# A change to a kernel

A Trainium2 kernel in raw Bass. Each change is traced through the code before it is run; then its result is given, and at the end why.

## The inputs

From the reference program:

~~~python
D_MODEL = 1024
BATCH = 1
SEQ = 512
DEPTH = 2
GLA_HEADS = 4
GLA_DK = 64
GLA_DV = 128
GLA_GATE_RANK = 16
GLA_GATE_TAU = 16.0
GLA_CHUNK = 64
ATT_HEADS = 8
ATT_HD = 64
DILATED_BRANCHES = ((128, 1), (512, 4), (2048, 16))
GLA_QK_W = GLA_HEADS * GLA_DK
GLA_V_W = GLA_HEADS * GLA_DV
ATT_W = ATT_HEADS * ATT_HD
AB_IN_W = 2 * GLA_QK_W + 2 * GLA_V_W + GLA_GATE_RANK + 3 * ATT_W
AB_OUT_W = GLA_V_W + ATT_W
D_RNN = 1024
RNN_BLOCKS = 8
RNN_BLOCK_W = D_RNN // RNN_BLOCKS
CONV_W = 4
LRU_C = 8.0
PEER_HEADS = 8
PEER_NKEYS = 128
PEER_EXPERTS = PEER_NKEYS * PEER_NKEYS
PEER_DQ = 256
PEER_TOPK = 16
PEER_BLOCK = 128
NORM_EPS = 1e-6
N_EVEN = (DEPTH + 1) // 2
N_ODD = DEPTH // 2
kernel_name = "hybrid_gla_dilated_rglru_peer"
_drawn_inputs = setup_inputs
def setup_inputs(seed: int = 0) -> dict:
    key = jax.random.key(seed)
    ks = jax.random.split(key, 24)
    nrm = jax.random.normal
    D = D_MODEL
    lru_u = jax.random.uniform(ks[14], (N_ODD, D_RNN), minval=0.9, maxval=0.999)
    lru_a = lru_u ** (1.0 / LRU_C)
    return {
        "x": nrm(ks[0], (BATCH, SEQ, D), jnp.float32),
        "mix_norm": 1.0 + 0.02 * nrm(ks[1], (DEPTH, D)),
        "ffn_norm": 1.0 + 0.02 * nrm(ks[2], (DEPTH, D)),
        "ab_w_in": nrm(ks[3], (N_EVEN, D, AB_IN_W)) * D ** -0.5,
        "gla_w_alpha": nrm(ks[4], (N_EVEN, GLA_GATE_RANK, GLA_QK_W)) * GLA_GATE_RANK ** -0.5,
        "gla_b_alpha": 0.1 * nrm(ks[5], (N_EVEN, GLA_QK_W)),
        "gla_head_gain": 1.0 + 0.02 * nrm(ks[6], (N_EVEN, GLA_V_W)),
        "ab_w_out": nrm(ks[7], (N_EVEN, AB_OUT_W, D)) * AB_OUT_W ** -0.5,
        "c_w_in": nrm(ks[8], (N_ODD, D, 2 * D_RNN)) * D ** -0.5,
        "c_conv_w": nrm(ks[9], (N_ODD, CONV_W, D_RNN)) * CONV_W ** -0.5,
        "c_conv_b": 0.02 * nrm(ks[10], (N_ODD, D_RNN)),
        "c_w_rgate": nrm(ks[11], (N_ODD, RNN_BLOCKS, RNN_BLOCK_W, RNN_BLOCK_W)) * RNN_BLOCK_W ** -0.5,
        "c_b_rgate": 0.02 * nrm(ks[12], (N_ODD, D_RNN)),
        "c_w_igate": nrm(ks[13], (N_ODD, RNN_BLOCKS, RNN_BLOCK_W, RNN_BLOCK_W)) * RNN_BLOCK_W ** -0.5,
        "c_b_igate": 0.02 * nrm(ks[15], (N_ODD, D_RNN)),
        "c_lambda": jnp.log(lru_a) - jnp.log1p(-lru_a),
        "c_w_out": nrm(ks[16], (N_ODD, D_RNN, D)) * D_RNN ** -0.5,
        "peer_w_query": nrm(ks[17], (DEPTH, D, PEER_HEADS * PEER_DQ)) * D ** -0.5,
        "peer_sub_keys": nrm(ks[18], (DEPTH, PEER_HEADS, 2, PEER_NKEYS, PEER_DQ // 2)) * (PEER_DQ // 2) ** -0.5,
        "peer_u": nrm(ks[19], (DEPTH, PEER_EXPERTS, D)) * D ** -0.5,
        "peer_v": nrm(ks[20], (DEPTH, PEER_EXPERTS, D)) * (PEER_HEADS * PEER_TOPK) ** -0.5,
        "final_norm": 1.0 + 0.02 * nrm(ks[21], (D,)),
    }
def setup_inputs(seed=0):
    import zlib
    import numpy as np
    out = dict(_drawn_inputs(seed))
    spreads = {}
    factors = {'ffn_norm': 6.536,
     'gla_b_alpha': 2.842,
     'gla_head_gain': 5.704,
     'c_b_rgate': 64.0,
     'c_b_igate': 39.407,
     'final_norm': 7.54}
    for name, (base, spread) in spreads.items():
        noise = np.random.default_rng([zlib.crc32(name.encode()), seed]).standard_normal(out[name].shape)
        drawn = base * np.exp(spread * noise) if base else spread * noise
        out[name] = __import__('jax').numpy.asarray(drawn.astype(out[name].dtype))
    for name, factor in factors.items():
        out[name] = (out[name] * factor).astype(out[name].dtype)
    return out
~~~

## The kernel

This version passes the check below. Parts that the changes do not touch are left out, as marked.

~~~python
import math
from contextlib import ExitStack
import numpy as np
import concourse.bass as bass
from concourse import mybir
F32 = mybir.dt.float32
I32 = mybir.dt.int32
U32 = mybir.dt.uint32
ALU = mybir.AluOpType
ACT = mybir.ActivationFunctionType
AX = mybir.AxisListType
P = 128
D = 1024
KD = D // P
T = 512
NT = T // P
EPS = 1e-6
BC = 256
GH, GDK, GDV, GRANK, GCHUNK = 4, 64, 128, 16, 64
GPAIRS = GH * GDK // P
GV_W = GH * GDV
# ... lines 22 to 27 left out
PH, PK, NKEYS = 8, 16, 128
HK = PH * PK
# ... lines 30 to 33 left out
NEG = -3.0e38
# ... lines 35 to 48 left out
    def sb(self, name, shape, dt=F32):
        return self.stack.enter_context(self.nc.sbuf_tensor(f"{self.name}_{name}", shape, dt))
    def at(self, name, place, shape, dt=F32):
# ... lines 52 to 54 left out
    def sem(self, name):
        return self.nc.alloc_semaphore(f"{self.name}_{name}")
# ... lines 57 to 59 left out
BUFS = 7
DIAGS = 3
HALF = T // 2
# ... lines 63 to 66 left out
    def part(self, name, first, shape, dt=F32):
        assert first + math.prod(shape[1:]) <= self.words, (name, first, shape)
        return self.s.at(name, self.base + first * 4, shape, dt)
    def sb(self, name, shape, dt=F32):
        first = self.next
        self.next = first + -(-math.prod(shape[1:]) // 8) * 8
        return self.part(name, first, shape, dt)
class Choice:
    PAIRS = PH // 2
    def __init__(self, nc, s, consts, scores, room):
        self.nc, self.iota, self.scores = nc, consts["iota"], scores
        self.work = room.sb("work", [P, 2, NKEYS])
        self.cv, self.ci = (room.sb(f"cand_{x}", [P, 2, NCAND]) for x in ("sum", "id"))
        self.at = room.sb("cand_at", [P, NCAND])
        at_pick = room.next
        self.pick = [room.sb(f"pick{k}", [P, PK, NCAND]) for k in range(2)]
        self.topf = room.part("topf", at_pick, [P, 4, PK])
        self.spare = room.part("cand_left", at_pick + PK * NCAND, [P, 2, NCAND])
        self.top = room.sb("top", [P, 2 * PH, PK])
        self.topi = room.sb("topi", [P, 2 * PH, PK], U32)
        self.best = room.sb("best", [P, PH, PK])
        self.posi = room.sb("posi", [P, 2, PK], U32)
        self.posf = room.sb("posf", [P, 2, PK])
        self.idf = room.sb("idf", [P, 2 * PK])
        self.idi = room.sb("idi", [P, 2, HK], I32)
        self.gate = room.sb("gate", [P, 2, HK])
# ... lines 93 to 100 stand in the diff
        dve.wait_ge(self.chain, self.links)
        self.nc.vector.memset(self.tick[:], 0.0)
    def best_of(self, dve, lists):
        nc, low, high = self.nc, slice(0, 8), slice(8, 16)
        for values, _, best, _ in lists:
            last = nc.vector.max(best[:, low], values)
        self.link(dve, last)
        for values, copy, best, _ in lists:
            last = nc.vector.match_replace(copy, best[:, low], values, NEG)
        for values, copy, best, at in lists:
            last = nc.vector.max_index(at[:, low], best[:, low], values)
        self.link(dve, last)
        for _, copy, best, _ in lists:
            last = nc.vector.max(best[:, high], copy)
        self.link(dve, last)
        for _, copy, best, at in lists:
            last = nc.vector.max_index(at[:, high], best[:, high], copy)
        self.link(dve, last)
    def positions(self):
# ... lines 120 to 159 stand in the diff
    def exponentials(self, act, p, g):
        act.wait_ge(self.diff, p * self.PAIRS + g + 1)
        heads = self.best[:, 2 * g:2 * g + 2]
        self.nc.scalar.activation(heads, heads, ACT.Exp).then_inc(self.exped, 1)
    def gates(self, dve, p, g):
        nc, heads = self.nc, slice(2 * g, 2 * g + 2)
        dve.wait_ge(self.exped, p * self.PAIRS + g + 1)
# ... lines 167 to 184 left out
class Experts:
    def __init__(self, nc, s, choice, A, consts, bank, resid, scale, gain_rows, ring, room):
        self.nc, self.choice, self.ident, self.ps, self.resid, self.scale = nc, choice, consts["ident"], bank, resid, scale
        self.uv, self.gain, self.ring = (A["uv0"], A["uv1"]), gain_rows, ring
        self.bufs = len(ring)
        self.hid = room.sb("hid", [P, HK])
        self.act_out = room.sb("act_out", [P, HK])
# ... lines 192 to 204 stand in the diff
                nc.gpsimd.indirect_dma_start(self.ring[n % self.bufs], None, self.uv[p // NT],
                                             bass.IndirectOffsetOnAxis(self.choice.idi[:, p % 2, k:k + 1], 0)).then_inc(
                                                 self.landed[n % self.bufs], 16)
    def row_inputs(self, dve, p):
        c = p % NT
        dve.wait_ge(self.gain_in, 16 if p < NT else 48)
        if p:
            dve.wait_ge(self.dotted, p * HK)
        self.nc.vector.scalar_tensor_tensor(self.ps[:, 6:8], self.resid[:, c].rearrange("p (a d) -> p a d", a=2), self.scale(p),
                                            self.gain[p // NT].rearrange("p (a d) -> p a d", a=2), ALU.mult, ALU.mult).then_inc(self.x_there, 1)
        dve.wait_ge(self.x_there, p + 1)
    def dot(self, dve, p, k):
# ... lines 217 to 219 left out
        self.nc.vector.tensor_tensor_reduce(out=row, in0=row, in1=self.ps[:, 6:8], scale=1.0, scalar=0.0, op0=ALU.mult, op1=ALU.add,
                                            accum_out=self.hid[:, k:k + 1]).then_inc(self.dotted, 1)
# ... lines 222 to 224 left out
    def place(self, dve, p, k):
        n = p * HK + k
        dve.wait_ge(self.gelued, n + 1)
        if k % (2 * PK) == 0:
            dve.wait_ge(self.choice.gated, p * self.choice.PAIRS + k // (2 * PK) + 1)
        if n >= DIAGS:
            dve.wait_ge(self.v_done, n - DIAGS + 1)
        self.nc.vector.tensor_scalar(self.diagonal[:, n % DIAGS], self.ident[:], self.act_out[:, k:k + 1],
                                     self.choice.gate[:, p % 2, k:k + 1], ALU.mult, ALU.mult).then_inc(self.placed, 1)
    def add(self, dve, p):
        dve.wait_ge(self.v_done, (p + 1) * HK)
# ... lines 236 to 241 stand in the diff
            pe.wait_ge(self.added, p)
        pe.wait_ge(self.placed, n + 1)
        wide = T if k == 0 else BC
        for a in range(D // wide):
# ... lines 246 to 251 stand in the diff
        self.nc, self.bufs, self.ps = nc, bufs, bank
        self.count = len(bufs)
        self.used, self.taken = s.sem("w_used"), s.sem("w_taken")
        self.loaded = [s.sem(f"w_loaded{k}") for k in range(self.count)]
    def load(self, sp, b, src):
        if b >= self.count:
            sp.wait_ge(self.used, b - self.count + 1)
        sp.dma_start(self.bufs[b % self.count], src).then_inc(self.loaded[b % self.count], 16)
    PIECES = 2 * KD
    def product(self, pe, b, xT, by_row, pieces=range(PIECES)):
        nc = self.nc
        w = self.bufs[b % self.count].rearrange("p (k c) -> p k c", k=KD)
        for n in pieces:
            a, d = divmod(n, KD)
            out, cols = self.ps[:, b % 2, a * HALF:(a + 1) * HALF], slice(a * P, (a + 1) * P)
# ... lines 267 to 280 left out
        self.nc, self.resid, self.gains, self.ident, self.ps = nc, resid, gains, ident, bank
        self.ss, self.ms, self.root, self.rs = (s.sb(f"n_{x}", [P, 8, 2]) for x in ("ss", "ms", "root", "rs"))
        self.squared, self.mean, self.rooted, self.scaled, self.normed, self.turned, self.x_there = (
            s.sem(f"n_{x}") for x in ("squared", "mean", "rooted", "scaled", "normed", "turned", "x_there"))
# ... lines 285 to 302 left out
    def mean_dve(self, dve, n):
        dve.wait_ge(self.squared, 2 * n + 2)
        self.nc.vector.tensor_scalar(self.ms[:, n], self.ss[:, n], 1.0 / D, EPS, ALU.mult, ALU.add).then_inc(self.mean, 1)
# ... lines 306 to 324 left out
class Tail:
    def __init__(self, nc, s, A, layer, out_blocks, firsts, weights, norms, bank, resid, scores, keys, q, rows, xT, choice):
        self.nc, self.layer, self.firsts, self.w, self.norms, self.ps, self.resid = nc, layer, firsts, weights, norms, bank, resid
        self.out_blocks, self.query_blocks, self.keys_dram = out_blocks, A["w_query"][layer], A["keysT"][layer]
        self.scores, self.keys, self.q, self.rows, self.xT, self.choice = scores, keys, q, rows, xT, choice
# ... lines 330 to 352 left out
    def act_scores(self, act, hf, i):
        m = hf * PH + i
        act.wait_ge(self.s_done, m + 1)
        if i == 0 and self.layer:
            act.wait_ge(self.choice.chosen, (2 * hf + 2) * self.choice.PAIRS)
        if i == 0:
            act.wait_ge(self.norms.scaled, self.n(hf) + 1)
        for t in range(2):
            last = self.nc.scalar.activation(self.scores[:, 2 * hf + t, 2 * i:2 * i + 2].rearrange("p o c -> p (o c)"),
                                             self.ps[:, 2 + m % 2, t * 2 * NKEYS:(t + 1) * 2 * NKEYS], ACT.Copy,
                                             scale=self.norms.rs[:, self.n(hf), t:t + 1])
        last.then_inc(self.s_taken, 1)
# ... lines 365 to 377 left out
    def pe_turn(self, pe, hf, i):
        pe.wait_ge(self.w.taken, self.firsts[hf] + i + 1)
        self.norms.turn_sums(pe, self.n(hf), i)
    def pe_query(self, pe, hf, i):
        if i == 0:
            pe.wait_ge(self.norms.x_there, KD * (self.n(hf) + 1))
# ... lines 384 to 395 stand in the diff
        pe.wait_ge(self.w.taken, self.firsts[hf] + 4 + i + 1)
        if m == 0:
# ... lines 398 to 406 left out
class First:
# ... lines 408 to 411 left out
    A_BANK, KV_BANK, O_BANK = ((2, 3), (2, 3)), ((5, 6), (2, 3)), ((4, 7), (2, 3))
    BIASES = (0, 0, 0, 2, 3, 4, 6, 7, 8, 8, 8, 8)
    def __init__(self, nc, s, A, weights, norms, bank, resid, ident, place, own, rows):
        self.nc, self.A, self.w, self.norms, self.ps, self.resid, self.ident = nc, A, weights, norms, bank, resid, ident
        self.mixed = rows, own("mixed", 0, [P, 2, D])[0]
# ... lines 417 to 419 left out
        self.gg = place("gla_gate", 4096, [P, 2, GV_W])
# ... lines 421 to 429 left out
        self.head_gain = place("head_gain", 15872, [P, GV_W])
        self.w_rank = place("w_rank", 16384, [P, KD, GRANK])
        self.b_alpha = place("b_alpha", 16512, [P, GPAIRS])
        M = GPAIRS
        self.rows = own("rows", 0, [P, 2, D])
        self.zt, self.e, self.ln, self.b, self.qd, self.ki, self.ke = (own(f"gla_{x}", 512 * k, [P, M, HALF]) for k, x in enumerate((
            "z", "e", "ln", "b", "qd", "ki", "ke")))
        self.sg = own("gla_sg", 1024, [P, 2, GV_W])
        self.keN = own("gla_k_rows", 3584, [P, 2, M, P])
        self.sq = own("gla_sq", 2048, [P, 2, GV_W])
        self.sc, self.pr, self.pT, self.bias = (own(f"att_{x}", 1024 * k, [P, 2, T])[1] for k, x in enumerate(("s", "p", "pT", "bias")))
        self.mixT = own("mixT", 0, [P, KD, HALF])
        self.ss, self.root = s.sb("gla_ss", [P, 2, GH]), s.sb("gla_root", [P, 2, GH])
        self.mx, self.nb, self.den, self.rden = (s.sb(f"att_{x}", [P, 2 * 2 * AH]) for x in ("mx", "nb", "den", "rden"))
        names = ("consts ranked glr z_done zb absd ed lnd scand expd ended eke_d ke_there k_turned rows_there dec_there a_done masked kv_done "
# ... lines 445 to 454 left out
    def link(self, dve, ins):
        self.links += 1
        ins.then_inc(self.chain, 1)
        dve.wait_ge(self.chain, self.links)
    def sp_constants(self, sp):
        A = self.A
        for dst, src in ((self.scan_mask[:], A["scan_mask"].partition_broadcast(P)), (self.causal[:], A["causal"]), (self.w_alpha[:], A["w_alpha"]),
                         (self.head_gain[:], A["head_gain"].partition_broadcast(P)), (self.w_rank[:], A["w_glr"]), (self.b_alpha[:], A["b_alpha"])):
# ... lines 463 to 465 left out
    def until(self, g, kind):
        return self.FIRST[g] + (kind - 6 * g) % self.IN + 1
# ... lines 468 to 524 left out
    def gla_out_pe(self, pe, g, t):
        if t == 0:
            pe.wait_ge(self.states, g + 1)
        pe.wait_ge(self.masked, 2 * g + t + 1)
        if t:
            pe.wait_ge(self.o_taken, 2 * g + t)
        for h in range(GH):
            m, hh = h // 2, h % 2
            r, cols, o = slice(GDK * hh, GDK * hh + GDK), slice(m * GDV, (m + 1) * GDV), self.O_BANK[g][hh]
            last = self.nc.tensor.matmul(self.ps[:, o, cols], self.att[:, t, h], self.gv[:, t, h * GDV:(h + 1) * GDV], start=True, stop=False)
            for c in (2 * t, 2 * t + 1):
                half = GCHUNK * (c % 2)
                last = self.nc.tensor.matmul(self.ps[half:half + GCHUNK, o, cols], self.qd[g][r, m, c * GCHUNK:(c + 1) * GCHUNK],
                                             self.state[r, m, c], start=False, stop=True)
        last.then_inc(self.o_done, 1)
# ... lines 540 to 547 left out
    def att_pe(self, pe, g, u):
# ... lines 549 to 569 left out
        if u >= 2:
# ... lines 571 to 576 left out
                                        self.av[:, k, h * AHD:(h + 1) * AHD], start=k == 0, stop=k == t)
# ... lines 578 to 585 stand in the diff
            if d % 2 == 1:
                last.then_inc(self.m_turned, 1)
    def out_wait_pe(self, pe, g):
        pe.wait_ge(self.m_there, 4 * (g + 1))
    def in_act(self, act, g, i):
# ... lines 591 to 593 left out
        heads, cols = slice(2 * (kind // 3), 2 * (kind // 3) + 2), slice((kind % 2) * HALF, (kind % 2 + 1) * HALF)
        dst = (self.aq[:, heads] if kind in (0, 3) else self.ak[:, heads, g * HALF:(g + 1) * HALF] if kind in (1, 4) else
# ... lines 596 to 609 left out
    def gla_decays_act(self, act, g):
        nc = self.nc
        act.wait_ge(self.scand, GPAIRS * (g + 1))
        nc.scalar.activation(self.e[g][:], self.b[g][:], ACT.Exp, scale=1.0 / GATE_TAU).then_inc(self.expd, 1)
        nc.scalar.activation(self.ln[g][:], self.b[g][:], ACT.Exp, scale=-1.0 / GATE_TAU).then_inc(self.expd, 1)
        act.wait_ge(self.ended, g + 1)
        nc.scalar.activation(self.zt[g][:], self.zt[g][:], ACT.Exp, scale=1.0 / GATE_TAU).then_inc(self.eke_d, 1)
    def gla_rows_act(self, act, g):
# ... lines 618 to 627 stand in the diff
        lo = self.O_BANK[g]
        for a in range(2):
            ins = self.nc.scalar.activation(o[:, a], self.ps[:, lo[a], 0:GPAIRS * GDV].rearrange("p (m v) -> p m v", v=GDV), ACT.Copy)
        ins.then_inc(self.o_taken, 1)
    def gla_root_act(self, act, g):
        act.wait_ge(self.ssd, g + 1)
        self.nc.scalar.activation(self.root[:], self.ss[:], ACT.Sqrt).then_inc(self.rooted, 1)
    def att_exp_act(self, act, g, u):
# ... lines 636 to 641 left out
        nc.scalar.activation(self.pr[:, x % 2, 0:w], self.sc[:, x % 2, 0:w], ACT.Exp, bias=self.nb[:, x:x + 1], scale=float(AHD) ** -0.5,
                             accum_out=self.den[:, x:x + 1]).then_inc(self.prob, 1)
    def att_keep_act(self, act, g, u):
# ... lines 645 to 648 left out
        if u >= 2:
# ... lines 650 to 657 stand in the diff
        self.nc.vector.memset(self.att[:], 0.0)
        self.nc.vector.memset(self.state[:, :, 0], 0.0)
# ... lines 660 to 691 left out
    def gla_states_dve(self, dve, g):
# ... lines 693 to 695 left out
        for c in range(chunks):
            for m in range(GPAIRS):
                at = m * HALF + c // 2 * GDV
                new, end = self.ps[:, self.KV_BANK[g][c % 2], at:at + GDV], (c + 1) * GCHUNK - 1
                last = nc.vector.scalar_tensor_tensor(self.state[:, m, c + 1], self.state[:, m, c], self.e[g][:, m, end:end + 1], new,
                                                      ALU.mult, ALU.add)
# ... lines 702 to 729 stand in the diff
            h, tl, t, x = self.unit(g, u)
# ... lines 731 to 735 left out
            nc.vector.tensor_tensor_reduce(out=self.sc[:, x % 2, 0:w], in0=self.raw(g, x, t), in1=self.bias[:, h % 2, T - w:T],
                                           scale=1.0, scalar=NEG, op0=ALU.add, op1=ALU.max,
                                           accum_out=self.mx[:, x:x + 1]).then_inc(self.biased, 1)
# ... lines 739 to 749 left out
class Recurrent:
# ... lines 751 to 753 left out
        self.nc, self.A, self.w, self.norms, self.tail, self.ps, self.xT, self.xb, self.gb, self.xc = nc, A, weights, norms, tail, bank, xT, xb, gb, xc
        self.ig, self.av, self.rg, self.rows, self.wr, self.wi, self.experts = ig, av, gb, rows, wr, wi, experts
# ... lines 756 to 765 left out
    def link(self, dve, ins):
        self.links += 1
        ins.then_inc(self.chain, 1)
        dve.wait_ge(self.chain, self.links)
    def sp_constants(self, sp):
        A = self.A
        for dst, src in ((self.wr[:], A["w_rgate"]), (self.wi[:], A["w_igate"]), (self.cw[:], A["conv_w"]),
                         (self.vec[:, 0], A["conv_b"]), (self.vec[:, 1], A["b_rgate"]), (self.vec[:, 2], A["b_igate"]),
                         (self.vec[:, 3], A["lam"])):
# ... lines 775 to 828 left out
        last = CONV - 1
# ... lines 830 to 908 left out
    def gates_pe(self, pe, hf, g):
# ... lines 910 to 912 left out
        if g >= 2:
            pe.wait_ge(self.gated, hf * RT + g - 1)
        elif g == 0:
            pe.wait_ge(self.norms.x_there, KD * (5 + 2 * hf))
        nc.tensor.matmul(self.ps[:, 2 + g % 2, 0:HALF], self.wr[:, g], self.xc[:, g], start=True, stop=True)
        nc.tensor.matmul(self.ps[:, 2 + g % 2, HALF:], self.wi[:, g], self.xc[:, g], start=True, stop=True).then_inc(self.g_done, 1)
class Final:
    def __init__(self, nc, s, resid, out, rows, gain, experts):
# ... lines 921 to 933 stand in the diff
    def root_act(self, act, c):
        act.wait_ge(self.mean, c + 1)
        self.nc.scalar.activation(self.root[:, c:c + 1], self.ms[:, c:c + 1], ACT.Sqrt).then_inc(self.rooted, 1)
    def mean_dve(self, dve, c):
        dve.wait_ge(self.squared, c + 1)
        self.nc.vector.tensor_scalar(self.ms[:, c:c + 1], self.ss[:, c:c + 1], 1.0 / D, EPS, ALU.mult, ALU.add).then_inc(self.mean, 1)
    def dve(self, dve, c):
        nc = self.nc
        dve.wait_ge(self.rooted, c + 1)
        nc.vector.reciprocal(self.rs[:, c:c + 1], self.root[:, c:c + 1]).then_inc(self.scaled, 1)
        dve.wait_ge(self.scaled, c + 1)
        nc.vector.scalar_tensor_tensor(self.rows[:, c], self.resid[:, c], self.rs[:, c:c + 1], self.gain, ALU.mult,
                                       ALU.mult).then_inc(self.there, 1)
# ... lines 947 to 962 left out
def trunk(nc, A, out):
    with Scope(nc, "main") as s:
        resid = s.sb("resid", [P, NT, D])
# ... lines 966 to 974 left out
        own = lambda name, at, shape: [part(f"{name}{k}", 4096 * k + at, shape) for k in range(2)]
        room.next = 8192 + 16520
        wbuf = room.sb("w_block", [P, 2, KD * BC])
        choice = Choice(nc, s, consts, scores, room)
        gain0 = room.sb("gain0", [P, D])
        weights = Weights(nc, s, [wbuf[:, k] for k in range(2)], bank)
        norms = Norms(nc, s, resid, gains, ident, bank)
        ring = room.sb("ring", [P, BUFS, 2 * D])
        mix0 = First(nc, s, A, weights, norms, bank, resid, ident, place, own, ring[:, 0].rearrange("p (t d) -> p t d", t=2))
        keys = place("keys", 12800, [P, 2 * PH * NKEYS])
        tail0 = Tail(nc, s, A, 0, A["w_out0"], (12, 36), weights, norms, bank, resid, scores, keys, place("q0", 4096, [P, 2, 2, HALF]),
# ... lines 986 to 993 left out
        scale = lambda p: norms.rs[:, p // 2 * 2 + 1, p % 2:p % 2 + 1]
        experts = Experts(nc, s, choice, A, consts, bank, resid, scale, gain_rows, [ring[:, k] for k in range(BUFS)], room)
        mix1 = Recurrent(nc, s, A, weights, norms, tail1, bank, xT, xb, own("gate_x", 0, [P, RT, HALF]), xc, own("i_gate", 2048, [P, RT, HALF]),
# ... lines 997 to 1008 stand in the diff
                mix0.sp_in(sp, 0, i)
            mix0.sp_constants(sp)
            sp.dma_start(resid[:, 2:4], x[:, 2:4]).then_inc(loaded[1], 16)
            sp.dma_start(iota[:], A["iota"].partition_broadcast(P)).then_inc(loaded[1], 16)
            tail0.sp_keys(sp)
            sp.dma_start(gain_rows[0], A["ffn_rows"][0].partition_broadcast(P)).then_inc(experts.gain_in, 16)
            for g in range(2):
                heads = 0
# ... lines 1017 to 1039 left out
            final.sp(sp)
        @block.gpsimd
        def _(pool):
# ... lines 1043 to 1053 stand in the diff
                    mix0.in_act(act, 0, n // weights.PIECES)
                if n == 33:
                    mix0.rank_act(act, 0)
                if n == 41:
                    mix0.gla_logs_act(act, 0)
                if n == 52:
# ... lines 1060 to 1073 stand in the diff
            tail0.act_squares(act, 0)
            norms.root_mean(act, 1)
            act.wait_ge(loaded[1], 32)
            for t in range(2):
                norms.squares(act, 2, mix0.rows[1], t)
            norms.root_mean(act, 2)
# ... lines 1080 to 1089 stand in the diff
                for k in range(HK):
                    experts.activate(act, p, k)
# ... lines 1092 to 1094 left out
                    if p == 0:
# ... lines 1096 to 1109 left out
                        if k == 70:
                            mix0.gla_rows_act(act, 1)
# ... lines 1112 to 1118 stand in the diff
                        if p * HK + k == ends(0, IN_AT, i) + 3:
                            mix0.in_act(act, 1, i)
# ... lines 1121 to 1128 left out
                    if p in tails:
                        tail, half = tails[p]
# ... lines 1131 to 1166 left out
                    if p == 2 * NT - 1:
                        if k in (10, 20, 30):
# ... lines 1169 to 1178 stand in the diff
            dve.wait_ge(mix0.consts, mix0.CONSTS)
            mix0.gla_z_dve(dve, 0)
            mix0.gla_scan_dve(dve, 0)
            for u in range(2 * AH + 2):
                mix0.att_dve(dve, 0, u)
                if u == 13:
                    mix0.gla_keys_dve(dve, 0)
# ... lines 1186 to 1195 stand in the diff
                norms.mean_dve(dve, n)
                norms.scale_dve(dve, n)
# ... lines 1198 to 1211 stand in the diff
                if p:
                    experts.row_inputs(dve, p)
                for k in range(HK):
# ... lines 1215 to 1221 left out
                    for q, at in sights(p, k):
                        for i in range(PH):
                            if at == HEAD_AT[q][i]:
                                if q % 2:
                                    choice.head(dve, q % NT, i)
                                else:
                                    tail, half = tails[q - 1]
                                    tail.rank_dve(dve, half, i)
# ... lines 1230 to 1236 stand in the diff
                        if k in (13, 29, 45):
                            choice.greatest(dve, k // 16 + 1)
# ... lines 1239 to 1254 left out
                        if k == 74:
                            mix0.gla_states_dve(dve, 1)
# ... lines 1257 to 1267 stand in the diff
                            mix0.att_dve(dve, 1, u)
                    if p in tails:
                        tail, half = tails[p]
# ... lines 1271 to 1296 left out
                    if p == 2 * NT - 1:
                        if k in (12, 22, 32):
                            final.mean_dve(dve, k // 10 - 1)
# ... lines 1300 to 1311 stand in the diff
                if n == 31:
                    mix0.rank_pe(pe, 0)
# ... lines 1314 to 1319 left out
                    mix0.gla_turn_pe(pe, 0)
                if n == 148:
# ... lines 1322 to 1329 stand in the diff
                tail0.pe_out(pe, 0, i, mix0.mixT[0])
# ... lines 1331 to 1338 stand in the diff
            for p in range(2 * NT):
                hf = 0 if p < NT else 1
                for k in range(HK):
                    experts.sum_rows(pe, p, k)
                    if p == 0:
                        if k == 0:
                            pe.wait_ge(norms.x_there, KD * 3)
# ... lines 1346 to 1397 left out
def kernel(**inputs):
# ... lines 1399 to 1411 left out
    wide = range(0, D, BC)
# ... lines 1413 to 1454 left out
    for name, a in arrays.items():
        feed[f"in_{name}"] = np.ascontiguousarray(a)
        A[name] = nc.dram_tensor(f"in_{name}", a.shape, mybir.dt.from_np(a.dtype), kind="ExternalInput").ap()
# ... lines 1458 to 1461 left out
~~~

## The check

Each version is built for the chip and then run in the instruction-level simulator with its race detector on. The run must end, and the outputs must be finite and agree with the reference within bounds. A version can fail by a data race, a semaphore race, a deadlock, NaN or inf, wrong values, a read of memory that it has not written, or a refusal by the build. The simulator fills memory that was never written with NaN and refuses most reads of bytes that still belong to an earlier tile. The race detector takes semaphore waits and drains, with what follows from them, as order. Queue order serves between TensorE's matmuls and transposes, except in the row-tile case below; on another engine it does not order a compute instruction's write after an earlier compute instruction's read, whatever the distance. It also counts as data races, when nothing orders them, two engines on one PSUM bank and 32-partition quadrant, reads included; two matmuls from different row tiles of one tiling mode into one bank and quadrant; and two Pool instructions in which different Q7 cores both read or both write the same 16 partitions, the cores being counted from each operand's start partition. A wait on an engine's compute instruction covers its earlier compute instructions. Most reads of SBUF or PSUM bytes last written under another tensor's name are refused, padding included.

## Change 1, to the kernel above

~~~diff
--- before.py
+++ after.py
@@ -93,8 +93,8 @@
         self.den = room.sb("den", [P, PH])
         self.tick = room.sb("tick", [P, 1])
         self.links = 0
-        self.chain, self.diff, self.exped, self.chosen, self.gated = (
-            s.sem(f"choice_{x}") for x in ("chain", "diff", "exped", "chosen", "gated"))
+        self.chain, self.diff, self.exped, self.first, self.chosen, self.gated = (
+            s.sem(f"choice_{x}") for x in ("chain", "diff", "exped", "first", "chosen", "gated"))
     def link(self, dve, ins):
         self.links += 1
         ins.then_inc(self.chain, 1)
@@ -120,40 +120,46 @@
         self.nc.vector.tensor_copy(self.at[:], self.iota[:, 0:NCAND])
     def head(self, dve, c, i):
         self.best_of(dve, [(self.scores[:, c, a], self.work[:, a % 2], self.top[:, a], self.topi[:, a]) for a in (2 * i, 2 * i + 1)])
-    def candidates(self, dve, g):
-        nc, halves = self.nc, slice(4 * g, 4 * g + 4)
-        self.link(dve, nc.vector.tensor_copy(self.topf[:], self.topi[:, halves]))
-        tf = self.topf[:].rearrange("p (h o) k -> p h o k", o=2)
+    def candidates(self, dve, g, ks=range(2)):
+        nc, n, of = self.nc, len(ks), slice(ks[0], ks[-1] + 1)
+        halves, own = slice(4 * g + 2 * ks[0], 4 * g + 2 * ks[-1] + 2), self.topf[:, 2 * ks[0]:2 * ks[-1] + 2]
+        self.link(dve, nc.vector.tensor_copy(own, self.topi[:, halves]))
+        tf = own.rearrange("p (h o) k -> p h o k", o=2)
         tv = self.top[:, halves].rearrange("p (h o) k -> p h o k", o=2)
         self.link(dve, nc.vector.tensor_scalar(tf[:, :, 0], tf[:, :, 0], float(NKEYS), None, ALU.mult))
         for src, dst in ((tv, self.cv), (tf, self.ci)):
             for a0, na, nb, at in CAND:
-                out = dst[:, :, at:at + na * nb].rearrange("p h (a b) -> p h a b", a=na)
-                one = src[:, :, 0, a0:a0 + na].unsqueeze(3).to_broadcast([P, 2, na, nb])
-                two = src[:, :, 1, 0:nb].unsqueeze(2).to_broadcast([P, 2, na, nb])
+                out = dst[:, of, at:at + na * nb].rearrange("p h (a b) -> p h a b", a=na)
+                one = src[:, :, 0, a0:a0 + na].unsqueeze(3).to_broadcast([P, n, na, nb])
+                two = src[:, :, 1, 0:nb].unsqueeze(2).to_broadcast([P, n, na, nb])
                 last = nc.vector.tensor_tensor(out, one, two, ALU.add)
         self.link(dve, last)
-    def greatest(self, dve, g):
-        self.best_of(dve, [(self.cv[:, k], self.spare[:, k], self.best[:, 2 * g + k], self.posi[:, k]) for k in range(2)])
-        self.link(dve, self.nc.vector.tensor_copy(self.posf[:], self.posi[:]))
-    def places(self, dve):
+    def greatest(self, dve, g, ks=range(2)):
+        of = slice(ks[0], ks[-1] + 1)
+        self.best_of(dve, [(self.cv[:, k], self.spare[:, k], self.best[:, 2 * g + k], self.posi[:, k]) for k in ks])
+        self.link(dve, self.nc.vector.tensor_copy(self.posf[:, of], self.posi[:, of]))
+    def places(self, dve, ks=range(2)):
         at = self.at[:].unsqueeze(1).to_broadcast([P, PK, NCAND])
-        for k in range(2):
+        for k in ks:
             pos = self.posf[:, k].unsqueeze(2).to_broadcast([P, PK, NCAND])
             last = self.nc.vector.tensor_tensor(self.pick[k][:], pos, at, ALU.is_equal)
         self.link(dve, last)
-    def picked(self, dve):
-        for k in range(2):
+    def picked(self, dve, ks=range(2)):
+        for k in ks:
             ids = self.ci[:, k].unsqueeze(1).to_broadcast([P, PK, NCAND])
             last = self.nc.vector.tensor_tensor(self.pick[k][:], self.pick[k][:], ids, ALU.mult)
         self.link(dve, last)
-    def numbers(self, dve, p, g):
+    def numbers(self, dve, p, g, ks=range(2)):
         nc = self.nc
-        for k in range(2):
+        for k in ks:
             last = nc.vector.tensor_reduce(self.idf[:, k * PK:(k + 1) * PK], self.pick[k][:], AX.X, ALU.add)
         self.link(dve, last)
-        slots, heads = slice(2 * g * PK, (2 * g + 2) * PK), slice(2 * g, 2 * g + 2)
-        nc.vector.tensor_copy(self.idi[:, p % 2, slots], self.idf[:]).then_inc(self.chosen, 1)
+        slots, heads = slice((2 * g + ks[0]) * PK, (2 * g + ks[-1] + 1) * PK), slice(2 * g, 2 * g + 2)
+        copied = nc.vector.tensor_copy(self.idi[:, p % 2, slots], self.idf[:, ks[0] * PK:(ks[-1] + 1) * PK])
+        if ks[-1] == 0:
+            copied.then_inc(self.first, 1)
+            return
+        copied.then_inc(self.chosen, 1)
         first = self.best[:, heads, 0:1].to_broadcast([P, 2, PK - 1])
         self.link(dve, nc.vector.tensor_tensor(self.best[:, heads, 1:], self.best[:, heads, 1:], first, ALU.subtract))
         nc.vector.memset(self.best[:, heads, 0:1], 0.0).then_inc(self.diff, 1)
@@ -192,13 +198,16 @@
         self.diagonal = room.sb("diagonal", [P, DIAGS, P])
         (self.gain_in, self.x_there, self.dotted, self.gelued, self.placed, self.v_done, self.added) = (s.sem(f"e_{x}") for x in (
              "gain_in", "x_there", "dotted", "gelued", "placed", "v_done", "added"))
+        self.half_done, self.half_added = s.sem("e_half_done"), s.sem("e_half_added")
         self.landed = [s.sem(f"landed{k}") for k in range(self.bufs)]
     def pool(self, pool):
         nc = self.nc
         for p in range(2 * NT):
             for k in range(HK):
                 n = p * HK + k
-                if k % (2 * PK) == 0:
+                if n == 0:
+                    pool.wait_ge(self.choice.first, 1)
+                elif n == PK or k % (2 * PK) == 0:
                     pool.wait_ge(self.choice.chosen, p * self.choice.PAIRS + k // (2 * PK) + 1)
                 if n >= self.bufs:
                     pool.wait_ge(self.v_done, n - self.bufs + 1)
@@ -236,6 +245,13 @@
         rows = self.resid[:, p % NT].rearrange("p (a d) -> p a d", a=2)
         self.nc.vector.tensor_tensor(rows, self.ps[:, 4:6], rows, ALU.add).then_inc(self.added, 1)
         dve.wait_ge(self.added, p + 1)
+    def add_halves(self, dve):
+        dve.wait_ge(self.half_done, 1)
+        for a in range(2):
+            if a:
+                dve.wait_ge(self.v_done, 2 * NT * HK)
+            half = self.resid[:, NT - 1, a * T:(a + 1) * T]
+            self.nc.vector.tensor_tensor(half, self.ps[:, 4 + a], half, ALU.add).then_inc(self.half_added, 1)
     def sum_rows(self, pe, p, k):
         n = p * HK + k
         if k == 0 and p:
@@ -246,6 +262,8 @@
             at = a * wide
             last = self.nc.tensor.matmul(self.ps[:, 4 + at // T, at % T:at % T + wide], self.diagonal[:, n % DIAGS],
                                          self.ring[n % self.bufs][:, D + at:D + at + wide], start=k == 0, stop=k == HK - 1 and at % T + wide == T)
+            if n == 2 * NT * HK - 1 and at + wide == T:
+                last.then_inc(self.half_done, 1)
         last.then_inc(self.v_done, 1)
 class Weights:
     def __init__(self, nc, s, bufs, bank):
@@ -384,12 +402,12 @@
         self.w.product(pe, self.firsts[hf] + 4 + i, self.xT, False)
         if i:
             self.pe_scores(pe, hf, i - 1)
-    def pe_query_piece(self, pe, hf, x):
+    def pe_query_piece(self, pe, hf, x, scores_at=7):
         i, n = divmod(x, self.w.PIECES)
         if x == 0:
             pe.wait_ge(self.norms.x_there, KD * (self.n(hf) + 1))
         self.w.product(pe, self.firsts[hf] + 4 + i, self.xT, False, (n,))
-        if n == 7 and i:
+        if n == scores_at and i:
             self.pe_scores(pe, hf, i - 1)
     def pe_scores(self, pe, hf, i):
         m = hf * PH + i
@@ -578,8 +596,9 @@
             last.then_inc(self.av_done, 1)
     def mix_turn_pe(self, pe, g):
         pe.wait_ge(self.av_taken, (g + 1) * 2 * AH)
-        pe.wait_ge(self.gla_done, g + 1)
-        for d in range(KD):
+        for d in (4, 5, 6, 7, 0, 1, 2, 3):
+            if d == 0:
+                pe.wait_ge(self.gla_done, g + 1)
             for t in range(2):
                 at = (d % 2) * HALF + t * P
                 last = self.nc.tensor.transpose(self.ps[:, d // 2, at:at + P], self.mixed[g][:, t, d * P:(d + 1) * P], self.ident[:])
@@ -618,10 +637,11 @@
         act.wait_ge(self.k_turned, g + 1)
         self.nc.scalar.activation(self.keN[g][:].rearrange("p t m k -> p m t k"),
                                   self.ps[:, self.T_BANK[g]].rearrange("p (m t k) -> p m t k", m=GPAIRS, t=2), ACT.Copy).then_inc(self.rows_there, 1)
-    def gla_silu_act(self, act, g):
+    def gla_silu_act(self, act, g, c):
         act.wait_ge(self.dec_there, g + 1)
-        act.wait_ge(self.w.taken, self.until(g, 11))
-        self.nc.scalar.activation(self.sg[g][:], self.gg[:], ACT.Sigmoid).then_inc(self.silu, 1)
+        act.wait_ge(self.w.taken, self.until(g, 10 + c))
+        cols = slice(c * BC, (c + 1) * BC)
+        self.nc.scalar.activation(self.sg[g][:, :, cols], self.gg[:, :, cols], ACT.Sigmoid).then_inc(self.silu, 1)
     def gla_out_act(self, act, g, t):
         act.wait_ge(self.o_done, 2 * g + t + 1)
         o = self.mixed[g][:, t, 0:GV_W].rearrange("p (m a v) -> p a m v", a=2, v=GDV)
@@ -650,8 +670,8 @@
             act.wait_ge(self.av_done, x - 1)
         nc.scalar.activation(self.pT[:, x % 2, 0:w], self.turned(g, x, t), ACT.Copy).then_inc(self.kept, 1)
     def mix_turn_act(self, act, g):
-        for k in range(4):
-            act.wait_ge(self.m_turned, 4 * g + k + 1)
+        for n, k in enumerate((2, 3, 0, 1)):
+            act.wait_ge(self.m_turned, 4 * g + n + 1)
             self.nc.scalar.activation(self.mixT[g][:, 2 * k:2 * k + 2], self.ps[:, k].rearrange("p (a t) -> p a t", a=2),
                                       ACT.Copy).then_inc(self.m_there, 1)
     def start_dve(self, dve):
@@ -702,28 +722,30 @@
             if c + 1 < chunks:
                 self.link(dve, last)
         last.then_inc(self.states, 1)
-    def gla_gate_dve(self, dve, g):
-        nc, sg = self.nc, self.sg[g][:]
-        dve.wait_ge(self.silu, g + 1)
-        self.link(dve, nc.vector.tensor_tensor(sg, sg, self.gg[:], ALU.mult))
-        self.link(dve, nc.vector.tensor_tensor(sg, sg, self.head_gain[:].unsqueeze(1).to_broadcast([P, 2, GV_W]), ALU.mult))
     def gla_squares_dve(self, dve, g):
         nc, o = self.nc, self.mixed[g][:, :, 0:GV_W]
         dve.wait_ge(self.o_taken, 2 * g + 2)
         self.link(dve, nc.vector.tensor_tensor(self.sq[g][:], o, o, ALU.mult))
         self.link(dve, nc.vector.tensor_reduce(self.ss[:], self.sq[g][:].rearrange("p t (h v) -> p t h v", v=GDV), AX.X, ALU.add))
         nc.vector.tensor_scalar(self.ss[:], self.ss[:], 1.0 / GDV, EPS, ALU.mult, ALU.add).then_inc(self.ssd, 1)
-    def gla_gated_dve(self, dve, g):
-        o = self.mixed[g][:, :, 0:GV_W]
-        self.link(dve, self.nc.vector.tensor_tensor(o, o, self.sg[g][:], ALU.mult))
-    def gla_out_dve(self, dve, g):
+    def gla_gated_dve(self, dve, g, c):
+        dve.wait_ge(self.silu, 2 * g + c + 1)
+        cols = slice(c * BC, (c + 1) * BC)
+        o, sg = self.mixed[g][:, :, cols], self.sg[g][:, :, cols]
+        self.link(dve, self.nc.vector.tensor_tensor(sg, sg, self.gg[:, :, cols], ALU.mult))
+        last = self.nc.vector.tensor_tensor(o, o, sg, ALU.mult)
+        if c:
+            last.then_inc(self.gla_done, 1)
+    def gla_scale_dve(self, dve, g):
         nc = self.nc
         dve.wait_ge(self.rooted, g + 1)
         self.link(dve, nc.vector.reciprocal(self.root[:], self.root[:]))
         for t in range(2):
             of = self.mixed[g][:, t, 0:GV_W].rearrange("p (h v) -> p h v", v=GDV)
             last = nc.vector.tensor_tensor(of, of, self.root[:, t].unsqueeze(2).to_broadcast([P, GH, GDV]), ALU.mult)
-        last.then_inc(self.gla_done, 1)
+        self.link(dve, last)
+        o = self.mixed[g][:, :, 0:GV_W]
+        self.link(dve, nc.vector.tensor_tensor(o, o, self.head_gain[:].unsqueeze(1).to_broadcast([P, 2, GV_W]), ALU.mult))
     def att_dve(self, dve, g, u):
         nc, scale = self.nc, float(AHD) ** -0.5
         if u < 2 * AH:
@@ -921,13 +943,41 @@
         self.nc, self.resid, self.rows, self.gain, self.experts = nc, resid, rows, gain, experts
         self.out = out.rearrange("(t p) d -> p t d", p=P)
         self.ss, self.ms, self.root, self.rs = (s.sb(f"f_{x}", [P, NT]) for x in ("ss", "ms", "root", "rs"))
-        self.squared, self.mean, self.rooted, self.scaled, self.there, self.stored = (s.sem(f"f_{x}") for x in (
-            "squared", "mean", "rooted", "scaled", "there", "stored"))
+        self.one, self.halves = s.sb("f_one", [P, 2]), s.sb("f_halves", [P, 2])
+        self.squared, self.mean, self.rooted, self.scaled, self.there, self.stored, self.one_there = (s.sem(f"f_{x}") for x in (
+            "squared", "mean", "rooted", "scaled", "there", "stored", "one_there"))
     def sp(self, sp):
-        for c in range(NT):
+        for c in range(NT - 1):
             sp.wait_ge(self.there, c + 1)
             sp.dma_start(self.out[:, c], self.rows[:, c]).then_inc(self.stored, 16)
-        sp.wait_ge(self.stored, NT * 16)
+        for a in range(2):
+            sp.wait_ge(self.there, NT + a)
+            sp.dma_start(self.out[:, NT - 1, a * T:(a + 1) * T], self.rows[:, NT - 1, a * T:(a + 1) * T]).then_inc(self.stored, 16)
+        sp.wait_ge(self.stored, (NT + 1) * 16)
+    def start_dve(self, dve):
+        self.nc.vector.memset(self.one[:, 0:1], 1.0).then_inc(self.one_there, 1)
+    def sqrt_act(self, act):
+        act.wait_ge(self.one_there, 1)
+        self.nc.scalar.activation(self.one[:, 1:2], self.one[:, 0:1], ACT.Sqrt)
+    def last_squares_act(self, act):
+        for a in range(2):
+            act.wait_ge(self.experts.half_added, a + 1)
+            cols = slice(a * T, (a + 1) * T)
+            self.nc.scalar.activation(self.rows[:, NT - 1, cols], self.resid[:, NT - 1, cols], ACT.Square, scale=float(D) ** -0.5,
+                                      accum_out=self.halves[:, a:a + 1]).then_inc(self.squared, 1)
+    def last_mean_dve(self, dve):
+        dve.wait_ge(self.squared, NT + 1)
+        self.nc.vector.scalar_tensor_tensor(self.ms[:, NT - 1:NT], self.halves[:, 0:1], EPS, self.halves[:, 1:2], ALU.add,
+                                            ALU.add).then_inc(self.mean, 1)
+    def last_dve(self, dve):
+        nc, c = self.nc, NT - 1
+        dve.wait_ge(self.rooted, NT)
+        nc.vector.reciprocal(self.rs[:, c:c + 1], self.root[:, c:c + 1]).then_inc(self.scaled, 1)
+        dve.wait_ge(self.scaled, NT)
+        for a in range(2):
+            cols = slice(a * T, (a + 1) * T)
+            nc.vector.scalar_tensor_tensor(self.rows[:, c, cols], self.resid[:, c, cols], self.rs[:, c:c + 1], self.gain[:, cols], ALU.mult,
+                                           ALU.mult).then_inc(self.there, 1)
     def squares_act(self, act, c):
         act.wait_ge(self.experts.added, NT + c + 1)
         self.nc.scalar.activation(self.rows[:, c], self.resid[:, c], ACT.Square, accum_out=self.ss[:, c:c + 1]).then_inc(self.squared, 1)
@@ -997,12 +1047,14 @@
                          av, rows1, wr, wi, experts)
         final = Final(nc, s, resid, out, part("f_rows", 0, [P, NT, D]), gain_rows[2], experts)
         loaded = [s.sem(f"loaded{k}") for k in range(2)]
+        x_in = [s.sem(f"x_in{t}") for t in range(2)]
         tails = {1: (tail0, 1), 3: (tail1, 0), 5: (tail1, 1)}
         block = s.block()
         @block.sync
         def _(sp):
             x = A["x"].rearrange("(t p) d -> p t d", p=P)
-            sp.dma_start(resid[:, 0:2], x[:, 0:2]).then_inc(loaded[0], 16)
+            for t in range(2):
+                sp.dma_start(resid[:, t], x[:, t]).then_inc(x_in[t], 16)
             sp.dma_start(ident[:], A["ident"]).then_inc(loaded[0], 16)
             sp.dma_start(gains[:], A["gains"]).then_inc(loaded[0], 16)
             for i in range(2):
@@ -1043,11 +1095,13 @@
             experts.pool(pool)
         @block.scalar
         def _(act):
-            act.wait_ge(loaded[0], 48)
+            final.sqrt_act(act)
             for t in range(2):
+                act.wait_ge(x_in[t], 16)
                 norms.squares(act, 0, mix0.rows[0], t)
             norms.root_mean(act, 0)
             norms.rows_scaled(act, 0, mix0.rows[0])
+            act.wait_ge(loaded[0], 32)
             norms.gains_in(act, 0, mix0.xT)
             for n in range(mix0.IN * weights.PIECES):
                 if n % weights.PIECES == weights.PIECES - 1:
@@ -1060,14 +1114,16 @@
                     mix0.gla_decays_act(act, 0)
                 if n == 143:
                     mix0.gla_rows_act(act, 0)
+                if n in (172, 178):
+                    mix0.gla_out_act(act, 0, n // 178)
+                if n == 186:
+                    mix0.gla_root_act(act, 0)
+                    mix0.gla_silu_act(act, 0, 0)
                 if n % 6 == 5 and 0 <= n // 6 - 8 < 2 * AH:
                     mix0.att_exp_act(act, 0, n // 6 - 8)
                 if n % 6 == 3 and 0 <= n // 6 - 9 < 2 * AH:
                     mix0.att_keep_act(act, 0, n // 6 - 9)
-            mix0.gla_silu_act(act, 0)
-            for t in range(2):
-                mix0.gla_out_act(act, 0, t)
-            mix0.gla_root_act(act, 0)
+            mix0.gla_silu_act(act, 0, 1)
             mix0.mix_turn_act(act, 0)
             for i in range(4):
                 tail0.act_gains(act, 0, i)
@@ -1080,10 +1136,9 @@
             norms.rows_scaled(act, 2, mix0.rows[1])
             for i in range(4):
                 tail0.act_q(act, 0, i)
-                if i:
-                    tail0.act_scores(act, 0, i - 1)
-                if i == 2:
-                    choice.exponentials(act, 0, 0)
+                if i < 3:
+                    tail0.act_scores(act, 0, i)
+            choice.exponentials(act, 0, 0)
             norms.gains_in(act, 2, mix0.xT)
             for p in range(2 * NT):
                 hf = 0 if p < NT else 1
@@ -1112,7 +1167,8 @@
                         if k in (78, 82):
                             mix0.gla_out_act(act, 1, (k - 78) // 4)
                         if k == 86:
-                            mix0.gla_silu_act(act, 1)
+                            mix0.gla_silu_act(act, 1, 0)
+                            mix0.gla_silu_act(act, 1, 1)
                         if k == 88:
                             mix0.gla_root_act(act, 1)
                     for i in range(mix0.IN):
@@ -1169,10 +1225,12 @@
                             final.squares_act(act, k // 10 - 1)
                         if k in (14, 24, 34):
                             final.root_act(act, k // 10 - 1)
-            final.squares_act(act, NT - 1)
+            final.sqrt_act(act)
+            final.last_squares_act(act)
             final.root_act(act, NT - 1)
         @block.vector
         def _(dve):
+            final.start_dve(dve)
             mix0.start_dve(dve)
             norms.mean_dve(dve, 0)
             norms.scale_dve(dve, 0)
@@ -1186,10 +1244,10 @@
                 if u in (15, 16):
                     mix0.gla_mask_dve(dve, 0, u - 15)
             mix0.gla_states_dve(dve, 0)
-            mix0.gla_gate_dve(dve, 0)
             mix0.gla_squares_dve(dve, 0)
-            mix0.gla_gated_dve(dve, 0)
-            mix0.gla_out_dve(dve, 0)
+            mix0.gla_scale_dve(dve, 0)
+            for c in range(2):
+                mix0.gla_gated_dve(dve, 0, c)
             for i in range(4):
                 tail0.out_dve(dve, 0, i)
             for n in (1, 2):
@@ -1198,14 +1256,13 @@
             dve.wait_ge(loaded[1], 32)
             choice.positions()
             experts.row_inputs(dve, 0)
-            for i in range(3):
+            for i in range(2):
                 tail0.rank_dve(dve, 0, i)
-                if i == 1:
-                    choice.candidates(dve, 0)
-                    choice.greatest(dve, 0)
-                    choice.places(dve)
-                    choice.picked(dve)
-                    choice.numbers(dve, 0, 0)
+                choice.candidates(dve, 0, (i,))
+                choice.greatest(dve, 0, (i,))
+                choice.places(dve, (i,))
+                choice.picked(dve, (i,))
+                choice.numbers(dve, 0, 0, (i,))
             choice.gates(dve, 0, 0)
             for p in range(2 * NT):
                 hf = 0 if p < NT else 1
@@ -1230,7 +1287,7 @@
                         for g in range(choice.PAIRS):
                             choice.step(dve, q, g, at - PAIR_AT[q][g])
                     if p == 0:
-                        if k in (9, 17, 25, 33, 41):
+                        if k in (5, 9, 17, 25, 33, 41):
                             tail0.rank_dve(dve, 0, k // 8 + 2)
                         if k in (11, 27, 43):
                             choice.candidates(dve, k // 16 + 1)
@@ -1257,11 +1314,9 @@
                         if k == 85:
                             mix0.gla_squares_dve(dve, 1)
                         if k == 90:
-                            mix0.gla_gate_dve(dve, 1)
-                        if k == 92:
-                            mix0.gla_gated_dve(dve, 1)
-                        if k == 95:
-                            mix0.gla_out_dve(dve, 1)
+                            mix0.gla_scale_dve(dve, 1)
+                        if k in (92, 94):
+                            mix0.gla_gated_dve(dve, 1, (k - 92) // 2)
                     if p == 1:
                         u = (k - ATT_AT - 4) // 2
                         if k % 2 == 0 and 0 <= u < 2 * AH + 2:
@@ -1300,12 +1355,12 @@
                         if k in (17, 27, 37):
                             final.dve(dve, k // 10 - 1)
             experts.place(dve, 2 * NT - 1, HK - 1)
-            experts.add(dve, 2 * NT - 1)
-            final.mean_dve(dve, NT - 1)
-            final.dve(dve, NT - 1)
+            experts.add_halves(dve)
+            final.last_mean_dve(dve)
+            final.last_dve(dve)
         @block.tensor
         def _(pe):
-            pe.wait_ge(loaded[0], 48)
+            pe.wait_ge(loaded[0], 32)
             mix0.turn_pe(pe, 0)
             for n in range(mix0.IN * weights.PIECES):
                 mix0.in_piece(pe, 0, n)
@@ -1322,8 +1377,8 @@
                     mix0.gla_scores_pe(pe, 0, 1)
                 if n == 163:
                     mix0.gla_kv_pe(pe, 0)
-            for t in range(2):
-                mix0.gla_out_pe(pe, 0, t)
+                if n in (169, 174):
+                    mix0.gla_out_pe(pe, 0, n // 174)
             mix0.mix_turn_pe(pe, 0)
             mix0.out_wait_pe(pe, 0)
             for i in range(4):
@@ -1331,8 +1386,8 @@
                 if i:
                     tail0.pe_turn(pe, 0, i - 1)
             tail0.pe_turn(pe, 0, 3)
-            for i in range(4):
-                tail0.pe_query(pe, 0, i)
+            for x in range(4 * weights.PIECES):
+                tail0.pe_query_piece(pe, 0, x, 3)
             pe.wait_ge(tail0.s_taken, 3)
             pe.wait_ge(weights.taken, tail0.firsts[0] + 8)
             mix0.turn_pe(pe, 1)
~~~

### Trace

**1. Hunks in order.**
- Choice gains the semaphore `first`. `candidates`, `greatest`, `places`, `picked` and `numbers` take `ks`, so one head of a pair can be handled alone.
- Experts gains `half_done`, `half_added` and `add_halves`. `pool` waits `first` at n=0 and `chosen` at n=16. `sum_rows` adds an increment on the last tile.
- `pe_query_piece` takes `scores_at`.
- `mix_turn_pe` transposes d=4..7 first and waits `gla_done` only at d=0. `mix_turn_act` copies banks 2, 3, 0, 1.
- `gla_silu_act` is split by column half c. `gla_gate_dve` is gone, `gla_gated_dve` is split by c, and `gla_scale_dve` applies root and head gain.
- Final gains `one`, `halves`, a split last tile and early Sqrt loads.
- x loads use `x_in`; `loaded[0]` now reaches 32.
- ACT and PE issue gla_out, root and silu for g=0 inside the input loop. DVE order changes to match.

**2. One head at a time in Choice.** `topf` lies on pick0's bytes and `spare` on the bytes at `at_pick + PK * NCAND`, the start of pick1. For ks=(0,), `own` is `topf[:,0:2]`, written then read over chain links. `greatest` writes `spare[:,0]` by `match_replace` and reads it back. `places` then writes pick0, and `numbers` reads it and links.

For ks=(1,), `own` is `topf[:,2:4]`, rewritten over pick0 after that link and before its own read. `spare[:,1]` is likewise written first. The slots are 0:16, then 16:32, and `first` reaches 1 before n=0. At n=16 the pool waits `chosen` 1. Nothing stale is read.

**3. x loads.** `x_in[t]` gets 16 from one DMA each. `loaded[0]` gets ident and gains, 32. ACT reads `resid[:, t]` after `x_in[t]`. PE waits `loaded[0]` 32 and then `turn_pe`; if that reads resid rows directly, is x covered? The body of `turn_pe` is left out. `rows_scaled` on ACT produces scaled rows into `mix0.rows[0]`, which suggests the transposes read those, but the lines are not printed. No fault can be shown here.

**4. Moved GLA calls for g=0: do the waits close into a cycle?** PE at n=169 waits `states` 1; DVE reaches it after its 18 attention steps and the kv product of n=163. ACT at n=172 waits `o_done` 1, from n=169. PE at n=174 waits `o_taken` 1, from ACT n=172. ACT at n=178 waits `o_done` 2. At n=186 the root waits `ssd`, which DVE gives after `o_taken` 2. `gla_silu_act(0,0)` waits block 10 taken, count 11, whose `in_act` is issued at n=175. Silu c=1 waits count 12, issued at n=191. No cycle appears.

Banks: gla_out writes 4 and 7 after a wait on `states`, which covers all earlier DVE reads. The two banks are read only by ACT until `o_taken`.

**5. `mix_turn_pe` before `gla_done`: PSUM.** d=4,5 write bank 2 and d=6,7 write bank 3 after `av_taken` 16. For g=0 the masks that read A_BANK (2,3) are issued by DVE at u=15 and 16, before the last attention step. Banks 0 and 1, read by `in_act` for blocks 10 and 11, are written only after `gla_done`, which hangs on silu 2 and so on both takes. For g=1, O_BANK (2,3) is read at k=78 and 82 of tile 0. DVE waits `o_taken` 4 at k=85, before its attention of tile 1, so `av_taken` 32 carries it. PSUM holds.

The `m_turned` counts also match: the increments come at d=5, 7, 1, 3, i.e. banks 2, 3, 0, 1, which is ACT's order.

**6. `mix_turn_act` before `gla_done`: the SBUF destination.** ACT writes `self.mixT[g][:, 2 * k:2 * k + 2]` with k=2 first, after `m_turned` 1 only. What lies in those bytes? `self.mixT = own("mixT", 0, [P, KD, HALF])` is 8 × 256 = 2048 words at offset 0. `own` gives `part(f"{name}{k}", 4096 * k + at, shape)`, so index 0 starts at word 0. Rows 4:6 are words 1024 to 1535, and rows 6:8 are 1536 to 2047.

`self.sg = own("gla_sg", 1024, [P, 2, GV_W])` is 2 × 512 words at 1024, i.e. words 1024 to 2047 of the same index. So mixT rows 4 to 7 are exactly `sg`.

**7. Is the last use of `sg[0]` ordered before that write?** DVE runs `gla_gated_dve(dve, 0, 1)` after `silu` 2: `tensor_tensor(sg, sg, self.gg[:, :, cols], ALU.mult)`, a link, then `tensor_tensor(o, o, sg, ALU.mult)` with `gla_done`. The c=1 columns are words 1280–1535 and 1792–2047.

ACT issues `gla_silu_act(act, 0, 1)`, which gives `silu` 2, and right after it `mix_turn_act(act, 0)`. Its first copy waits `m_turned` 1. That comes from the transpose of d=5, behind `av_taken` 16 and the PE queue, with no `gla_done` in front. `av_taken` is raised by DVE attention steps, issued before `gla_states_dve`, so it says nothing about `gla_gated_dve`. The wait `pe.wait_ge(self.gla_done, g + 1)` stands at d=0, behind both of those increments.

Before the change, `gla_done` preceded every transpose and so every mixT write. Now ACT's writes to words 1024–2047 for k=2 and 3 have no order against DVE's reads and writes of `sg[0]`. Different engines synchronise only through semaphores, as the Trainium skill's architecture page states.

**8. Is the overlap real in time as well?** The transposes of d=4..7 need only finished attention rows, so they run straight after PE's last piece. ACT's copy can start as soon as the c=1 sigmoid ends, the event that also starts DVE's two products. Both then work on the same bytes, and the second product may read `sg` bytes just replaced by mixT. An unordered write and read is already a data race; wrong bytes or a refused foreign read would come with it.

For g=1 the same aliasing is covered: the gated products at k=92 and 94 of tile 0 precede DVE's attention of tile 1, so `av_taken` 32 orders them.

**9. The rest, briefly.**
- `half_done` rises at the last tile's n when at=256, as 256+256=512. DVE then reads bank 4 while PE writes bank 5; separate banks do not collide. The second half waits `v_done`.
- `there` runs to NT+1, and `sp` waits NT+0 and NT+1. `stored` reaches 5 × 16.
- Last squares: scale 1/32 squared gives 1/1024, and EPS is added once.
- `one[:,0:1]` is written by DVE before ACT reads it.
- Query scores: scores(i) go out at piece 3 of block i+1, after q i is taken; `act_scores(i)` follows `act_q(i)`, with no cycle.

**10. Weighing.** The one fault found is the reordered mix turn for g=0: ACT's mixT rows 4 to 7 land on `sg[0]` while DVE still uses it, and no semaphore links the two. It lies early in the kernel and holds on every schedule as a missing order. A refused read of `sg` bytes overwritten under mixT's name is the next possibility, from the same cause. The forecast is a data race.

Verdict before the run: it fails with a data race (chance of passing: 4 in 100).

### Result

The version failed with a data race.

~~~text
RaceCondition: Single-core race (core 0)
WRITE(main_mixT0_119) without proper synchronization with prior op WRITE(main_gla_sg0_105) which is DVE instruction #112, but this WRITE is only synchronized with DVE instructions through #107.
Prior Instruction I-7700 : DVE TensorTensor wait:S[main_m_silu]>=1 out=[dt.float32@main_gla_sg0_105_set:[[1024, 128], [512, 2], [1, 256]]] in=[dt.float32@main_gla_sg0_105_set:[[1024, 128], [512, 2], [1, 256]], dt.float32@main_gla_gate_76_set:[[1024, 128], [512, 2], [1, 256]]] op=AluOpType.mult  update:S[main_m_chain]++1
Current Instruction I-4685 : ACT Activation wait:S[main_m_m_turned]>=1 out=[dt.float32@main_mixT0_119_set+1024:[[2048, 128], [1, 512]]] in=[dt.float32@main_bank_set+1024:[[4096, 128], [1, 512]], 0, 1, 0] func=ActivationFunctionType.Copy  update:S[main_m_m_there]++1
~~~

## Trying a fix

Steps 6 to 8 found this fault. ACT's `main_mixT0` write at +1024, behind `m_turned` 1, meets DVE #112, the c=0 product on `main_gla_sg0` waiting `silu` 1; ACT is ordered only through #107. The repair must put `gla_done` before ACT's first copy.

~~~diff
--- before.py
+++ after.py
@@ -671,4 +671,5 @@
         nc.scalar.activation(self.pT[:, x % 2, 0:w], self.turned(g, x, t), ACT.Copy).then_inc(self.kept, 1)
     def mix_turn_act(self, act, g):
+        act.wait_ge(self.gla_done, g + 1)
         for n, k in enumerate((2, 3, 0, 1)):
             act.wait_ge(self.m_turned, 4 * g + n + 1)
~~~

`gla_done` rides on DVE's last product, so its wait covers every earlier use of `sg[g]`, both column halves included. ACT has already issued both sigmoids and the root, so no cycle closes, and the count g + 1 is the one PE uses. PE keeps its early transposes into banks 2 and 3. No space is added. The remaining risk is a second fault in the moved calls or the split last tile, hidden behind this early stop. Chance of passing: 83 in 100.

The patched version passed the check.

The run confirms that the added wait closes the race. The patched version was not run on a chip. It cures the fault: DVE's last `sg[0]` product now precedes the first copy. It gives up only the overlap of ACT's copies for k=2 and 3 with the gated products. "The repair must put `gla_done`" is too strong: `sg` could leave words 0 to 2047, given order against the tenants of its new words.

## Why change 1 failed

The rule is the check's: between two engines only semaphore waits and drains, with what follows from them, count as order. The Trainium skill's architecture page calls unsynchronised access to one memory a real hazard, so a chip could mix `sg` and `mixT` bytes. In the earlier kernel `gla_done` preceded every transpose, and so every `mixT` write.

The trace in hindsight. The forecast was right. Steps 6 and 7 decided it: the word ranges of `mixT` rows 4 to 7 and of `sg`, and the missing `gla_done` before `m_turned` 1.

Step 7 worked with the c=1 product, words 1280–1535 and 1792–2047. The message names the c=0 product, at words 1024–1279 and 1536–1791. The trace's wider finding, all of `sg[0]`, includes it.

Step 1 is wrong on one point: of the two sigmoids for g=0, only that for c=0 is issued inside ACT's input loop. `mix0.gla_silu_act(act, 0, 1)` stands after the loop, as step 7 reads it.

Step 3 was left open on the body of `turn_pe`. The patched version changes nothing there and passes, which settles that doubt for the check. Step 5's mask reads and `av_taken` source, and part of step 4, rest on left-out lines.

To carry over. When a wait is moved behind the first part of a split or reordered stage, list every buffer sharing bytes with that part's destination, and check that each one's last use, on whatever engine, is still ordered before the early write.
